# A change to a kernel

A Trainium2 kernel in raw Bass. Each change is traced through the code before it is run; then its result is given, and at the end why.

## The inputs

From the reference program:

~~~python
D_MODEL = 2048
BATCH = 1
SEQ = 256
DEPTH = 1
MLA_HEADS = 8
MLA_NOPE = 128
MLA_ROPE = 64
MLA_V = 128
KV_RANK = 512
ROPE_THETA = 10000.0
MLA_WIDTH = MLA_HEADS * MLA_V
DIFF_HEADS = 8
DIFF_QK = 64
DIFF_V = 2 * DIFF_QK
DIFF_WIDTH = DIFF_HEADS * DIFF_V
Q_BLOCK = 128
EPS = 1e-6
NEG_INF = -1e30
SPLITS = (
    MLA_HEADS * (MLA_NOPE + MLA_ROPE),
    KV_RANK,
    MLA_ROPE,
    DIFF_HEADS * 2 * DIFF_QK,
    DIFF_HEADS * 2 * DIFF_QK,
    DIFF_WIDTH,
    MLA_WIDTH,
    DIFF_WIDTH,
    D_MODEL,
    D_MODEL,
)
IN_WIDTH = sum(SPLITS)
kernel_name = "hybrid_mla_diffattn_gated_block"
_drawn_inputs = setup_inputs
def setup_inputs(seed: int = 0) -> dict:
    key = jax.random.key(seed)
    ks = jax.random.split(key, 20)
    f32 = jnp.float32
    def w(k, shape, fan_in, mult=1.0):
        return jax.random.normal(k, shape, f32) * (mult * fan_in ** -0.5)
    def gain(k, shape):
        return 1.0 + 0.02 * jax.random.normal(k, shape, f32)
    x = jax.random.normal(ks[0], (BATCH, SEQ, D_MODEL), f32)
    c = jax.random.normal(ks[1], (BATCH, D_MODEL), f32)
    positions = jnp.broadcast_to(jnp.arange(SEQ, dtype=jnp.int32)[None, :], (BATCH, SEQ))
    return {
        "x": x,
        "c": c,
        "positions": positions,
        "w_ada": w(ks[2], (DEPTH, D_MODEL, 3 * D_MODEL), D_MODEL, 0.2),
        "b_ada": 0.01 * jax.random.normal(ks[3], (DEPTH, 3 * D_MODEL), f32),
        "g_pre": gain(ks[4], (DEPTH, D_MODEL)),
        "w_in": w(ks[5], (DEPTH, D_MODEL, IN_WIDTH), D_MODEL),
        "g_kv": gain(ks[6], (DEPTH, KV_RANK)),
        "w_ukv": w(ks[7], (DEPTH, KV_RANK, MLA_HEADS * (MLA_NOPE + MLA_V)), KV_RANK),
        "lambda_q1": 0.1 * jax.random.normal(ks[8], (DEPTH, DIFF_QK), f32),
        "lambda_k1": 0.1 * jax.random.normal(ks[9], (DEPTH, DIFF_QK), f32),
        "lambda_q2": 0.1 * jax.random.normal(ks[10], (DEPTH, DIFF_QK), f32),
        "lambda_k2": 0.1 * jax.random.normal(ks[11], (DEPTH, DIFF_QK), f32),
        "g_subln": gain(ks[12], (DEPTH, DIFF_V)),
        "w_o_mla": w(ks[13], (DEPTH, MLA_WIDTH, D_MODEL), MLA_WIDTH),
        "w_o_diff": w(ks[14], (DEPTH, DIFF_WIDTH, D_MODEL), DIFF_WIDTH),
        "w_out": w(ks[15], (DEPTH, D_MODEL, D_MODEL), D_MODEL),
        "g_post": gain(ks[16], (DEPTH, D_MODEL)),
    }
def setup_inputs(seed=0):
    import zlib
    import numpy as np
    out = dict(_drawn_inputs(seed))
    spreads = {}
    factors = {'b_ada': 4.638,
     'g_pre': 8.0,
     'g_kv': 8.0,
     'lambda_q1': 3.606,
     'lambda_k1': 193.784,
     'lambda_q2': 200.0,
     'g_subln': 143.095,
     'g_post': 80.458,
     'lambda_k2': 3.066}
    for name, (base, spread) in spreads.items():
        noise = np.random.default_rng([zlib.crc32(name.encode()), seed]).standard_normal(out[name].shape)
        drawn = base * np.exp(spread * noise) if base else spread * noise
        out[name] = __import__('jax').numpy.asarray(drawn.astype(out[name].dtype))
    for name, factor in factors.items():
        out[name] = (out[name] * factor).astype(out[name].dtype)
    return out
~~~

## The kernel

This version passes the check below. Parts that the changes do not touch are left out, as marked.

~~~python
from contextlib import ExitStack
import math
import concourse.bass as bass
from concourse import mybir
F32 = mybir.dt.float32
F32R = mybir.dt.float32r
BF16 = mybir.dt.bfloat16
I32 = mybir.dt.int32
ALU = mybir.AluOpType
ACT = mybir.ActivationFunctionType
AX_X = mybir.AxisListType.X
P = 128
D = 2048
SEQ = 256
TOK = SEQ // P
KT = D // P
CH = 512
HEADS = 8
NOPE = 128
ROPE = 64
HALF = ROPE // 2
QH = NOPE + ROPE
# ... lines 23 to 31 left out
RING = 4
# ... lines 33 to 45 left out
def make_jobs():
    jobs = [("kr", 0), ("gate", 1), ("vd", 0), ("gate", 2), ("vd", 1), ("gate", 3)]
    jobs += [("ukv", i) for i in range(4)]
    jobs += [("qd", 0), ("qd", 1), ("kd", 0), ("kd", 1)]
    for n in range(4):
        jobs += [("mm", n), ("wom", n)]
    for n in range(4):
        jobs += [("md", n), ("wod", n)]
    jobs += [("wout", n) for n in range(4)]
    return jobs
TURN = "turn"
PERIODS = [
# ... lines 58 to 73 stand in the diff
    EARLY_PAIRS[job] = EARLY_PAIRS.get(job, 0) + len(pairs)
FIRST_ON_PE = {(7, 1)}
POOL_PART = [()] * 8
OUT_PARTS = [(t, slice(c, c + CH)) for t in range(TOK) for c in range(0, D, CH)]
OUT_PARTS[-1:] = [(TOK - 1, slice(c, c + CH // 2)) for c in (D - CH, D - CH // 2)]
LAST_GROUP = 3
PIECES_OF = {"kr": 1, "ukv": 2, "wom": 4, "wod": 4}
def hybrid_block(nc, x, c, positions, w_ada, b_ada, g_pre, w_in, g_kv, w_ukv,
# ... lines 82 to 85 left out
    visit_end = []
    first_part = []
    sum_before = {}
# ... lines 89 to 106 left out
    for a, (kind, n) in enumerate(make_jobs(), start=2):
# ... lines 108 to 113 left out
    NP = len(pieces)
# ... lines 115 to 119 left out
    def early_bank(v):
        return 4 + 2 * (v % 2)
# ... lines 122 to 132 left out
    act_after = {p: [] for p in range(-1, NP)}
    dve_after = {p: [] for p in range(-1, NP)}
    with ExitStack() as ctx:
# ... lines 136 to 155 left out
        w_hi, w_lo = w_both[:, :, 0, :], w_both[:, :, 1, :]
# ... lines 157 to 191 left out
        q_tok = sb("q_tok", [P, TOK, HEADS * QH], F32, r_b)
# ... lines 193 to 206 left out
        stage = sb("stage", [P, TOK, CH], F32)
# ... lines 208 to 218 left out
        ident = sb("ident", [P, P], F32)
# ... lines 220 to 247 left out
        ps = ctx.enter_context(nc.psum_tensor("ps", [P, 8, CH], F32))
        def sem(name):
            return ctx.enter_context(nc.semaphore(name))
        raw_in = [sem(f"raw_in{i}") for i in range(RING)]
        ada_in = [sem(f"ada_in{i}") for i in range(ADA_RING)]
        gate_in = [sem(f"gate_in{i}") for i in range(2)]
        hi_done, lo_done, lo_pool, piece_used = sem("hi_done"), sem("lo_done"), sem("lo_pool"), sem("piece_used")
# ... lines 255 to 264 left out
        ada_used, ada_joined, ada_turned, ada_read, mod_ready = (
            sem("ada_used"), sem("ada_joined"), sem("ada_turned"), sem("ada_read"), sem("mod_ready"))
        gain_base_ready = sem("gain_base_ready")
        h_full_ready, h_hi_ready, h_lo_ready = sem("h_full_ready"), sem("h_hi_ready"), sem("h_lo_ready")
# ... lines 269 to 284 left out
            sem("x_again_in"), sem("out_ready"), sem("out_done"))
        y_made = sem("y_made")
        y_squared = [sem(f"y_squared{t}") for t in range(TOK)]
        yg_ready = sem("yg_ready")
# ... lines 289 to 295 stand in the diff
        block = ctx.enter_context(nc.Block())
        by_dve = [a for a in range(2, 2 + len(make_jobs())) if pieces[start[a]][1] in ("vd", "gate", "wom", "wod")]
        by_act = [a for a in range(2 + len(make_jobs())) if a not in by_dve]
        def dve_reads(kind, n):
            return by_dve.index(acc_of[kind, n]) + 1
        def wait_lo(eng, p):
            if p in POOL_LO:
                eng.wait_ge(lo_pool, POOL_LO.index(p) + 1)
# ... lines 304 to 316 stand in the diff
            elif pieces[start[a]][1] == "wout":
                eng.wait_ge(yg_ready, TOK * (pieces[start[a]][2] + 1))
            else:
                eng.wait_ge(acc_read_act, by_act.index(a) + 1)
        MLA0 = last_piece("ukv", 0) + 6
        DIFF0 = first_piece("mm", 0) + 4
        mla_at = [(MLA0 + 4 * h, MLA0 + 4 * h + 4, MLA0 + 4 * h + 6, MLA0 + 4 * h + 8) for h in range(HEADS)]
        diff_at = [(DIFF0 + 5 * h, DIFF0 + 5 * h + 5, DIFF0 + 5 * h + 7, DIFF0 + 5 * h + 10) for h in range(HEADS)]
        G_QN, G_CKV, G_QR, G_KR, G_KN, G_D = 0, 4, 6, 8, 9, 13
# ... lines 326 to 328 left out
        def group_bank(g):
            return 4 + g % 4 if g < G_KN else 5
        turn_at = {j: place for place, j in sum_before.items()}
        ada_after = {}
# ... lines 333 to 339 stand in the diff
        def turn_visits(j):
            return sum(end < turn_at[j] for end in visit_end)
        def turn_bank(j):
            return early_bank(turn_visits(j))
        first_use = {}
        for p in range(PH1):
            first_use.setdefault(pieces[p][3], p)
        acc_of_group = lambda j: ada_acc if j % 2 == 0 else ada_acc2
        ada_slot = lambda n: ada_rings[n % ADA_RING // 4][:, n % 4, :, :, :]
        GATE0 = first_piece("ukv", 2) + 2
        gate_row_at = [GATE0 + r * 5 // 8 for r in range(4 * KT)]
# ... lines 351 to 353 left out
        for r, place in enumerate(gate_row_at):
            gate_rows_on.setdefault(place, []).append(r)
        POST0 = first_piece("mm", 0) + 14
        @block.sync
        def _(sp):
            for t in range(TOK):
                sp.dma_start(x_tok[:, t, :], x[0, t * P:(t + 1) * P, :]).then_inc(x_in[t], 16)
            def load_ada(j, q):
                n = j * (KT // 2) + q
                if n >= ADA_RING:
                    sp.wait_ge(ada_used, n - ADA_RING + 1)
# ... lines 365 to 395 left out
            def load_piece(p, kind, n, i):
                if p >= RING:
                    wait_lo(sp, p - RING)
                dst = w_raw[:, p % RING, :]
                dst = dst.rearrange("p (t n) -> p t n", n=ROPE if kind == "kr" else CH)
                sp.dma_start(dst, piece_source(kind, n, i)).then_inc(raw_in[p % RING], 16)
# ... lines 402 to 404 left out
            for p, (a, kind, n, i, first, last) in enumerate(pieces):
# ... lines 406 to 423 left out
                if kind == "wout" and n >= 1 and i % 2 == 0 and n < 3:
                    part = (n - 1) * 4 + i // 2
                    t, half = part // 4, slice(part % 4 * CH, (part % 4 + 1) * CH)
                    sp.wait_ge(piece_used, last_piece("md", 3) + 1)
                    sp.dma_start(x_again[:, t, half], x[0, t * P:(t + 1) * P, half]).then_inc(x_again_in, 16)
            for k, (t, part) in enumerate(OUT_PARTS):
                sp.wait_ge(out_ready, k + 1)
                sp.dma_start(out[0, t * P:(t + 1) * P, part], yg[:, t, part]).then_inc(out_done, 16)
            sp.wait_ge(out_done, 16 * len(OUT_PARTS))
        @block.gpsimd
        def _(pool):
            nc.gpsimd.memset(ident[:, :], 0.0).then_inc(pool_step, 1)
# ... lines 436 to 446 left out
            def inverse_root(k, need, count, width):
                pool.wait_ge(need, count)
                nc.gpsimd.tensor_scalar(variance[:, k, :], sumsq[:, k, :], 1.0 / width, EPS,
                                        ALU.mult, ALU.add).then_inc(var_ready, 1)
# ... lines 451 to 453 left out
            for t in range(TOK):
                pool.wait_ge(x_sq, t + 1)
                nc.gpsimd.tensor_scalar(variance[:, R_X, t:t + 1], sumsq[:, R_X, t:t + 1], 1.0 / D, EPS,
                                        ALU.mult, ALU.add).then_inc(x_var, 1)
# ... lines 458 to 476 left out
            def head_root(h):
# ... lines 478 to 480 left out
                nc.gpsimd.tensor_scalar(variance[:, k, :], sumsq[:, k, :], 1.0 / P, EPS * SQ_SCALE ** 2,
                                        ALU.mult, ALU.add).then_inc(var_ready, 1)
# ... lines 483 to 491 left out
            for t in range(TOK):
                pool.wait_ge(y_sums, 1)
                pool.wait_ge(y_squared[t], 4)
                nc.gpsimd.tensor_scalar(variance[:, R_Y, t:t + 1], y_sq[:, t, 3:4], 1.0 / D, sumsq[:, R_Y, t:t + 1],
                                        ALU.mult, ALU.add).then_inc(var_ready, 1)
# ... lines 497 to 500 left out
        def act_copy_group(g, dst):
            def run(eng):
                eng.wait_ge(tr_made, g + 1)
                act.copy(dst, ps[:, group_bank(g), 0:dst_size(dst)]).then_inc(tr_copied, 1)
# ... lines 505 to 515 left out
        def act_read(a, body):
            def run(eng):
                eng.wait_ge(piece_used, end[a] + 1)
                body(eng, banks(a)).then_inc(acc_read_act, 1)
            return run
        def read_q(n):
            def body(eng, b):
                eng.wait_ge(ada_used, (KT // 2) ** 2)
# ... lines 524 to 527 left out
        def square_ckv(eng):
            wait_visit(eng, LAST_VISIT["ckv", 0])
            eng.wait_ge(h_hi_ready, KT // 2 - 1)
            for t in range(TOK):
                ins = act.activation(act_junk[:, t, :], stage[:, t, :], ACT.Square, accum_out=sumsq[:, R_CKV, t:t + 1])
            ins.then_inc(ckv_sq, 1)
        def read_kr(eng, b):
            return act.copy(kr_raw[:, :], ps[:, b, 0:SEQ])
        def act_silu(n):
            def run(eng):
                if n == 0:
                    wait_all_visits(eng)
                    eng.wait_ge(ada_used, (KT // 2) ** 2)
                else:
                    eng.wait_ge(acc_read_dve, dve_reads("gate", n))
                act.activation(silu_gate[:, n // 2, :, n % 2 * CH:(n % 2 + 1) * CH], gate_part_sum[:, n, :, :],
                               ACT.Silu).then_inc(silu_ready, 1)
            return run
        def part_sum(job):
            kind, n = job
# ... lines 548 to 555 stand in the diff
                if n >= 2:
                    eng.wait_ge(tr_made, G_KN + n - 1)
                else:
                    eng.wait_ge(tr_made, G_CKV + 2)
                for t in range(TOK):
                    both = ps[:, b + t, :].rearrange("p (h w d) -> p h w d", h=2, w=2)
                    act.copy(stage[:, t, (n % 2) * 256:(n % 2) * 256 + 256].rearrange("p (h d) -> p h d", h=2),
                             both[:, :, 0, :])
                    ins = act.copy(v_mla[:, t, 2 * n:2 * n + 2, :], both[:, :, 1, :])
# ... lines 565 to 613 left out
        def act_copy_probs(m):
            def run(eng):
                eng.wait_ge(pT_made, m + 1)
                if m >= 1:
                    eng.wait_ge(pv_done, m)
                act.copy(probsT[:, :], ps[:, 6, 0:KEYS]).then_inc(pT_copied, 1)
            return run
        def act_o_hi(m):
            def run(eng):
                eng.wait_ge(oT_made, m + 1)
                scale = 1.0 if m < HEADS else cols[:, NVEC:NVEC + 1]
                act.activation(o_hi[:, m, :], ps[:, 7, SEQ:2 * SEQ], ACT.Copy, scale=scale).then_inc(o_hi_ready, 1)
            return run
        def act_gate_row(n):
            def run(eng):
                rows = slice(n * P // 4, (n + 1) * P // 4)
                eng.wait_ge(gate_summed, n + 1)
                act.copy(gate_rows[rows, :], ps[rows, 6, :]).then_inc(gate_copied, 1)
            return run
        def act_m_hi(n):
            def run(eng):
                eng.wait_ge(mT_made, n + 1)
                act.copy(m_hi[:, 4 * n:4 * n + 4, :], ps[:, 4:6, :]).then_inc(m_hi_ready, 1)
            return run
        def read_y(n):
            def body(eng):
                b = banks(acc_of["wout", n])
                for t in range(TOK):
                    if t == 0:
                        eng.wait_ge(y_made, n + 1)
                    else:
                        eng.wait_ge(piece_used, end[acc_of["wout", n]] + 1)
# ... lines 646 to 649 left out
        act_junk = sb("act_junk", [P, TOK, CH], F32, r_o_hi)
        def sin_cos(eng):
            eng.wait_ge(angles_ready, 1)
            act.activation(sin[:, :, :].rearrange("p t i -> p (t i)"), angle[:, 3, :], ACT.Sin)
            act.activation(cos[:, :, :].rearrange("p t i -> p (t i)"), angle[:, 4, :], ACT.Sin).then_inc(cossin_ready, 1)
        act_after[PH1 - 1].append(sin_cos)
        for n in range(2):
# ... lines 657 to 664 stand in the diff
        for n in range(4):
            act_after[last_piece("ukv", n) + 3].append(act_read(acc_of["ukv", n], read_ukv(n)))
        for k, (kind, n) in enumerate((("qd", 0), ("qd", 1), ("kd", 0), ("kd", 1))):
            act_after[last_piece(kind, n) + 3].append(act_read(acc_of[kind, n], read_qk(k)))
        for h in range(HEADS):
            s, t, v, g = mla_at[h]
            act_after[s + 5].append(act_exps(h))
            act_after[t + 4].append(act_copy_probs(h))
            act_after[g + 4].append(act_o_hi(h))
            s, t, v, g = diff_at[h]
            act_after[s + 6].append(act_exps(HEADS + h))
            act_after[t + 4].append(act_copy_probs(HEADS + h))
            act_after[g + 4].append(act_o_hi(HEADS + h))
        for n in range(4):
            act_after[last_piece("mm", n) + 5].append(act_read(acc_of["mm", n], read_sigmoid(n)))
# ... lines 680 to 691 left out
        for k, (kind, n) in enumerate((("qd", 0), ("qd", 1), ("kd", 0), ("kd", 1))):
            for g in range(2):
                group_at[G_D + 2 * k + g] = (last_piece(kind, n) + 2 + 2 * g, last_piece(kind, n) + 5 + 2 * g)
        for g in range(N_GROUPS):
            at_pe, at_act = group_at[g]
            if g < G_CKV:
                dst = qnT[:, 2 * g:2 * g + 2, :]
            elif G_QR <= g < G_KR:
                dst = qrT[:, 2 * (g - G_QR):2 * (g - G_QR) + 2, :]
# ... lines 701 to 707 left out
            elif g < G_D:
                dst = knT[:, 2 * (g - G_KN):2 * (g - G_KN) + 2, :]
            else:
                k = g - G_D
                dst = (qdT if k < 4 else kdT)[:, 2 * (k % 4):2 * (k % 4) + 2, :]
# ... lines 713 to 718 left out
        def _(eng):
# ... lines 720 to 740 left out
            def sum_mod(j):
# ... lines 742 to 745 left out
                ins.then_inc(ada_read, 1)
            def make_h(j):
                eng.wait_ge(ada_read, j)
# ... lines 749 to 762 left out
                else:
                    eng.wait_ge(h_lo_ready, j - 1)
# ... lines 765 to 769 left out
            for p, (a, kind, n, i, first, last) in enumerate(pieces):
                eng.wait_ge(raw_in[p % RING], 16 * (p // RING + 1))
                if p >= RING:
                    eng.wait_ge(piece_used, p - RING + 1)
                if kind == "kr":
                    act.copy(kr_half(p, 0), kr_raw_piece(p)).then_inc(hi_done, 1)
                else:
                    act.copy(w_hi[:, p % RING, :], w_raw[:, p % RING, :]).then_inc(hi_done, 1)
                for work in act_after[p]:
                    work(eng)
                if p == 0:
                    make_first_h()
                if p in h_after:
# ... lines 783 to 788 stand in the diff
            steps[0] += 1
            ins.then_inc(dve_step, 1)
            eng.wait_ge(dve_step, steps[0])
        def dve_rope(t, src, dst, heads):
            def run(eng):
                c_ = cos[:, t:t + 1, :].to_broadcast([P, heads, HALF])
                s_ = sin[:, t:t + 1, :].to_broadcast([P, heads, HALF])
                a, b = rot_a[:, 0:heads, :], rot_b[:, 0:heads, :]
                x1, x2 = src[:, :, 0:HALF], src[:, :, HALF:ROPE]
                dve.tensor_tensor(a, x1, c_, ALU.mult)
                link(eng, dve.tensor_tensor(b, x2, s_, ALU.mult))
                link(eng, dve.tensor_tensor(dst[:, :, 0:HALF], a, b, ALU.subtract))
                dve.tensor_tensor(a, x2, c_, ALU.mult)
                link(eng, dve.tensor_tensor(b, x1, s_, ALU.mult))
                link(eng, dve.tensor_tensor(dst[:, :, HALF:ROPE], a, b, ALU.add))
            return run
        def q_rope(t):
            def run(eng):
                if t == 0:
                    eng.wait_ge(acc_read_act, 2)
                    wait_visit(eng, LAST_VISIT["q", 2])
                    eng.wait_ge(cossin_ready, 1)
                src = q_tok[:, t, :].rearrange("p (h d) -> p h d", d=QH)[:, :, NOPE:QH]
                dve_rope(t, src, qr_tok[:, t, :, :], HEADS)(eng)
            return run
        def join_kr(eng):
# ... lines 815 to 818 left out
            dve.tensor_tensor(kr_tok[:, :, :], kr_tok[:, :, :], parts[:, :, 0, :], ALU.add).then_inc(kr_ready, 1)
# ... lines 820 to 846 left out
        def mla_max(h):
            def run(eng):
                eng.wait_ge(scores_ready, h + 1)
                diagonal = ps[:, 4, 0:2 * SEQ].rearrange("p (b n) -> p b n", b=2)[:, :, 0:P]
                link(eng, dve.tensor_tensor(diagonal, diagonal, causal[:, :].unsqueeze(1).to_broadcast([P, 2, P]), ALU.add))
                dve.reduce_max(maxes[:, h % 2, 0:1], ps[:, 4, 0:P], AX_X)
                link(eng, dve.reduce_max(maxes[:, h % 2, 1:2], ps[:, 4, P:KEYS], AX_X))
                if h >= 2:
                    eng.wait_ge(exps_done, h - 1)
# ... lines 856 to 875 stand in the diff
                eng.wait_ge(piece_used, end[a] + 1)
                wait_all_visits(eng)
                part = part_sum(job)
                dst = part if job[0] == "gate" else v_diff[:, :, job[1] * CH:(job[1] + 1) * CH]
                dve.tensor_tensor(dst, part, ps[:, banks(a):banks(a) + TOK, :], ALU.add).then_inc(acc_read_dve, 1)
            return run
        def mla_out(h):
            def run(eng):
                eng.wait_ge(pv_done, h + 1)
                link(eng, dve.reciprocal(recip[:, h % 2, 0:2], sums[:, h % 2, 0:2]))
                if h == 0:
                    eng.wait_ge(silu_ready, 4)
                if h >= 1:
                    eng.wait_ge(oT_made, h)
                for t in range(TOK):
                    ins = dve.scalar_tensor_tensor(
                        out=o_gated[:, t, :], in0=ps[:, 7, t * P:(t + 1) * P], scalar=recip[:, h % 2, t:t + 1],
                        in1=silu_gate[:, 0, t, h * P:(h + 1) * P], op0=ALU.mult, op1=ALU.mult)
                ins.then_inc(o_gated_ready, 1)
            return run
        def dve_o_lo(m):
            def run(eng):
                src = ps[:, 7, SEQ:2 * SEQ]
                eng.wait_ge(o_hi_ready, m + 1)
                if m < HEADS:
                    ins = dve.tensor_tensor(o_lo[:, m, :], src, o_hi[:, m, :].bitcast(F32), ALU.subtract)
                else:
                    ins = dve.scalar_tensor_tensor(out=o_lo[:, m, :], in0=src, scalar=cols[:, NVEC:NVEC + 1],
                                                   in1=o_hi[:, m, :].bitcast(F32), op0=ALU.mult, op1=ALU.subtract)
                ins.then_inc(o_lo_ready, 1)
            return run
        def diff_scores(h):
            m = HEADS + h
            def run(eng):
                if m % 2 == h % 2 and m >= 2:
                    eng.wait_ge(pT_made, m - 1)
                eng.wait_ge(scores_ready, m + 1)
                dst = probs[:, m % 2, :, :]
                link(eng, dve.scalar_tensor_tensor(
                    out=dst, in0=dist[:, :].unsqueeze(1).to_broadcast([P, 2, KEYS]),
                    scalar=-SLOPES[h] / DIFF_SCALE, in1=ps[:, 4:6, 0:KEYS], op0=ALU.mult, op1=ALU.add))
                dve.tensor_reduce(maxes[:, m % 2, 0:2], dst[:, :, 0:P], AX_X, ALU.max).then_inc(scores_read, 1)
                link(eng, dve.tensor_reduce(maxes[:, m % 2, 2:4], dst[:, :, P:KEYS], AX_X, ALU.max))
                by_map = lambda x: x[:, m % 2, :].rearrange("p (b w) -> p b w", w=2)
                dve.scalar_tensor_tensor(out=by_map(neg_max), in0=by_map(maxes), scalar=-DIFF_SCALE,
                                         in1=first_shift.unsqueeze(1).to_broadcast([P, 2, 2]),
                                         op0=ALU.mult, op1=ALU.add).then_inc(max_ready, 1)
# ... lines 923 to 925 left out
            def run(eng):
                eng.wait_ge(exps_done, m + 1)
                link(eng, dve.reciprocal(recip[:, m % 2, :], sums[:, m % 2, :]))
                by_map = lambda x, w: x[:, m % 2, :].rearrange("p (b w) -> p b w", w=2)[:, :, w]
                dve.tensor_scalar(first_scale[:, m % 2, 0, :], by_map(recip, 0), SQ_SCALE, None, ALU.mult)
                dve.tensor_copy(first_scale[:, m % 2, 1, :], by_map(recip, 0))
                link(eng, dve.scalar_tensor_tensor(out=ratio[:, m % 2, :], in0=by_map(recip, 1), scalar=neg_lam[:, 0:1],
                                                   in1=by_map(sums, 0), op0=ALU.mult, op1=ALU.mult))
                for b, (lo, hi) in enumerate(((0, P), (P, KEYS))):
                    ins = dve.scalar_tensor_tensor(
                        out=probs[:, m % 2, 0, lo:hi], in0=probs[:, m % 2, 1, lo:hi], scalar=ratio[:, m % 2, b:b + 1],
                        in1=probs[:, m % 2, 0, lo:hi], op0=ALU.mult, op1=ALU.add)
                ins.then_inc(weights_ready, 1)
            return run
        def head_squares(h):
            def run(eng):
                eng.wait_ge(pv_done, HEADS + h + 1)
                for t in range(TOK):
                    ins = dve.tensor_scalar(tmp[:, t * P:(t + 1) * P], ps[:, 7, t * P:(t + 1) * P],
                                            first_scale[:, h % 2, 0, t:t + 1], SQ_CLAMP, ALU.mult, ALU.min)
                link(eng, ins)
                for t in range(TOK):
                    part = tmp[:, t * P:(t + 1) * P]
                    ins = dve.scalar_tensor_tensor(out=tmp[:, SEQ + t * P:SEQ + (t + 1) * P], in0=part, scalar=-SQ_CLAMP,
                                                   in1=part, op0=ALU.max, op1=ALU.mult,
                                                   accum_out=sumsq[:, R_HEAD + h, t:t + 1])
                ins.then_inc(head_sq, 1)
            return run
        def diff_out(h):
            def run(eng):
                eng.wait_ge(rstd_ready, R_HEAD + h)
                eng.wait_ge(oT_made, HEADS + h)
                for t in range(TOK):
                    ins = dve.scalar_tensor_tensor(
                        out=o_gated[:, t, :], in0=ps[:, 7, t * P:(t + 1) * P], scalar=rstd[:, R_HEAD + h, t:t + 1],
                        in1=silu_gate[:, 1, t, h * P:(h + 1) * P], op0=ALU.mult, op1=ALU.mult)
                ins.then_inc(o_gated_ready, 1)
            return run
        def merge_mla(n):
            def run(eng):
                a = acc_of["wom", n]
                eng.wait_ge(piece_used, end[a] + 1)
                eng.wait_ge(acc_read_act, by_act.index(acc_of["mm", n]) + 1)
                for t in range(TOK):
                    ins = dve.tensor_tensor(merged[:, t, n * CH:(n + 1) * CH], ps[:, banks(a) + t, :],
                                            stage[:, t, :], ALU.mult)
                ins.then_inc(acc_read_dve, 1)
            return run
        def merge_diff(n):
            def run(eng):
                a = acc_of["wod", n]
                eng.wait_ge(piece_used, end[a] + 1)
                eng.wait_ge(acc_read_act, by_act.index(acc_of["md", n]) + 1)
                for t in range(TOK):
                    link(eng, dve.tensor_tensor(stage[:, t, :], ps[:, banks(a) + t, :], stage[:, t, :], ALU.mult))
                    part = merged[:, t, n * CH:(n + 1) * CH]
                    link(eng, dve.tensor_tensor(part, part, stage[:, t, :], ALU.add))
                dve.memset(gain_tmp[:, 0:1], 0.0).then_inc(acc_read_dve, 1)
            return run
        def dve_m_lo(n):
            def run(eng):
                eng.wait_ge(m_hi_ready, n + 1)
                dve.tensor_tensor(m_lo[:, 4 * n:4 * n + 4, :].rearrange("p (b k) s -> p b (k s)", b=2), ps[:, 4:6, :],
                                  m_hi[:, 4 * n:4 * n + 4, :].rearrange("p (b k) s -> p b (k s)", b=2).bitcast(F32),
                                  ALU.subtract).then_inc(m_lo_ready, 1)
            return run
        def add_rows(eng, acc, src, cc, fresh, last, signal):
            if fresh:
                ins = dve.tensor_scalar(acc, src, cc, None, ALU.mult)
            else:
                eng.wait_ge(*last)
# ... lines 997 to 999 left out
            def run(eng):
                n, k, t = r // KT, r // 2, r % 2
                eng.wait_ge(gate_in[k % 2], 16 * (k // 2 + 1))
                if r == 0:
                    eng.wait_ge(ada_turned, KT // 2)
                if r % KT == 0 and n >= 2:
                    eng.wait_ge(gate_summed, n - 1)
                add_rows(eng, ada_acc[:, n % 2, :], gate_ring[:, k % 2, t * CH:(t + 1) * CH],
                         cols[:, V_C + r % KT:V_C + r % KT + 1], r % KT == 0, (gate_used, r), gate_used)
            return run
        def gate_finish(eng):
            eng.wait_ge(gate_copied, 4)
            eng.wait_ge(bias_in, 16 * 8)
            link(eng, dve.tensor_tensor(gate_rows[:, :], gate_rows[:, :], bias_gain[:, 0, :], ALU.add))
            dve.tensor_tensor(gate_rows[:, :], gate_rows[:, :], bias_gain[:, 1, :], ALU.mult).then_inc(gg_ready, 1)
        def y_gain(n, tiles):
            def run(eng):
                a = acc_of["wout", n]
                if n == 0:
                    eng.wait_ge(post_in, 16 * 16)
                    eng.wait_ge(piece_used, last_piece("md", 3) + 1)
                for t in tiles:
                    eng.wait_ge(y_squared[t], n + 1)
                    ins = dve.tensor_tensor(yg[:, t, n * CH:(n + 1) * CH], ps[:, banks(a) + t, :],
# ... lines 1024 to 1031 stand in the diff
                dve_after[end[a] + 2].append(add_late(job))
        dve_after[PH1 + 4].append(scale_ckv)
        dve_after[PH1 + 5].append(q_rope(0))
        dve_after[PH1 + 5].append(join_kr)
        dve_after[PH1 + 6].append(q_rope(1))
        dve_after[PH1 + 7].append(kr_rope)
        dve_after[group_at[G_CKV][1]].append(dve_ckv_lo)
        for h in range(HEADS):
            s, t, v, g = mla_at[h]
            dve_after[s + 4].append(mla_max(h))
            dve_after[v + 4].append(mla_out(h))
            dve_after[g + 4].append(dve_o_lo(h))
            s, t, v, g = diff_at[h]
            dve_after[g + 4].append(dve_o_lo(HEADS + h))
            dve_after[v + 4].append(head_squares(h))
# ... lines 1047 to 1061 left out
        def _(eng):
            def ada_part(j, q):
# ... lines 1064 to 1067 left out
                acc = acc_of_group(j)
                joined = q == KT // 2 - 1
                if joined:
                    eng.wait_ge(ada_odd, n)
                    eng.wait_ge(ada_used, n)
                    dve.tensor_tensor(acc[:, 0, :], acc[:, 0, :], acc[:, 1, :], ALU.add).then_inc(ada_joined, 1)
# ... lines 1074 to 1093 left out
            def first_mod():
# ... lines 1095 to 1097 left out
                dve.tensor_tensor(mod_gain[:, 0:2], mod_gain[:, 0:2], cols[:, V_SCALE:V_SCALE + 2],
                                  ALU.add).then_inc(mod_first, 1)
            def make_first_h_lo():
# ... lines 1101 to 1103 left out
                for k in range(2):
                    dve.tensor_scalar(full[k], xnT[:, k, :], mod_gain[:, k:k + 1], mod_shift[:, k:k + 1], ALU.mult,
                                      ALU.add).then_inc(h_first_full, 1)
# ... lines 1107 to 1110 left out
            def make_h_lo(j):
                eng.wait_ge(h_full_ready, j)
                dve.tensor_tensor(h_lo[:, 2 * j:2 * j + 2, :].rearrange("p k s -> p (k s)"), stage[:, 0, :],
                                  h_hi[:, 2 * j:2 * j + 2, :].rearrange("p k s -> p (k s)").bitcast(F32),
                                  ALU.subtract).then_inc(h_lo_ready, 1)
# ... lines 1116 to 1147 left out
            def mix_products():
# ... lines 1149 to 1151 left out
                dve.tensor_reduce(lam_dot[:, :], lam_prod[:, :, :], AX_X, ALU.add).then_inc(lam_dots, 1)
# ... lines 1153 to 1172 left out
            def make_diag(t):
                eng.wait_ge(x_root, t + 1)
                dve.tensor_scalar(x_diag[:, t, :], ident[:, :], rstd[:, R_X, t:t + 1], None, ALU.mult).then_inc(diag_ready, 1)
# ... lines 1176 to 1188 left out
            for p, (a, kind, n, i, first, last) in enumerate(pieces):
# ... lines 1190 to 1201 left out
                elif p not in POOL_LO:
                    dve.tensor_tensor(w_lo[:, p % RING, :], w_raw[:, p % RING, :],
                                      w_hi[:, p % RING, :].bitcast(F32), ALU.subtract).then_inc(lo_done, 1)
# ... lines 1205 to 1222 left out
            dve.tensor_scalar(sumsq[:, R_Y, :], sumsq[:, R_Y, :], 1.0 / D, EPS, ALU.mult, ALU.add).then_inc(y_sums, 1)
            for t in range(TOK):
# ... lines 1225 to 1227 left out
                for tile, part in OUT_PARTS:
                    if tile == t:
                        dve.scalar_tensor_tensor(out=yg[:, t, part], in0=yg[:, t, part], scalar=rstd[:, R_Y, t:t + 1],
                                                 in1=x_again[:, t, part], op0=ALU.mult,
                                                 op1=ALU.add).then_inc(out_ready, 1)
        @block.tensor
        def _(pe):
            mm = nc.tensor.matmul
            tr = nc.tensor.transpose
            def turn_ada(j):
                pe.wait_ge(ada_used, (j + 1) * (KT // 2))
                if j >= 2:
                    pe.wait_ge(ada_read, j - 1)
                if turn_visits(j) >= 2:
# ... lines 1242 to 1248 stand in the diff
                    ins = mm(ps[:, 2, b:b + 1], lhsT=src(b), rhs=cc, start=first and b == 0, stop=False,
                             skip_group_check=True)
                return ins
            def keep_clock(count):
                for i in range(count):
                    mm(ps[:, 3, 0:P], lhsT=x_tok[:, 0, 0:P], rhs=x_diag[:, 0, :], start=True, stop=True)
# ... lines 1255 to 1261 left out
            def first_acc(t, done, first=False):
                pe.wait_ge(done, KT // 2)
                return first_sum(lambda b: ada_acc[:, t, b * P:(b + 1) * P], ones[:, 0:1], first)
            def group(g):
# ... lines 1266 to 1277 left out
                if G_KN <= g < G_D:
                    pe.wait_ge(acc_read_act, by_act.index(acc_of["ukv", g - G_KN]) + 1)
                if g >= G_D:
                    kind, n = (("qd", 0), ("qd", 1), ("kd", 0), ("kd", 1))[(g - G_D) // 2]
                    pe.wait_ge(acc_read_act, by_act.index(acc_of[kind, n]) + 1)
# ... lines 1283 to 1308 left out
            def mla_scores(h):
# ... lines 1310 to 1312 left out
                for t, (lo, keys) in enumerate(((0, P), (P, SEQ))):
                    q = slice(t * P, (t + 1) * P)
                    mm(ps[:, 4, lo:lo + keys], lhsT=qnT[:, h, q], rhs=knT[:, h, 0:keys], start=t == 0, stop=False,
                       skip_group_check=True)
# ... lines 1317 to 1344 left out
            def values(m):
# ... lines 1346 to 1349 left out
                if m == HEADS:
                    pe.wait_ge(acc_read_dve, dve_reads("vd", 1))
# ... lines 1352 to 1355 left out
                mm(ps[:, 7, P:2 * P], lhsT=probsT[:, 2 * P:3 * P], rhs=v(1), start=False, stop=True).then_inc(pv_done, 1)
# ... lines 1357 to 1372 left out
            def gate_sum(n):
# ... lines 1374 to 1378 left out
                turned = sum(at[1] <= gate_sum_at[n] for at in mla_at + diff_at)
                if turned:
                    pe.wait_ge(pT_copied, turned)
                mm(ps[:, 6, :], lhsT=ones[:, :], rhs=ada_acc[:, n % 2, :], start=True, stop=True).then_inc(gate_summed, 1)
            def turn_kr():
                pe.wait_ge(acc_read_act, by_act.index(acc_of["kr", 0]) + 1)
# ... lines 1385 to 1404 left out
            tr(ps[:, 7, 0:NVEC], vec_rows[0:NVEC, :], ident[0:NVEC, 0:NVEC]).then_inc(cols_T, 1)
            pe.wait_ge(cols_ready, 1)
            for g in range(KT // 2):
# ... lines 1408 to 1412 left out
                for b in range(4):
                    ins = mm(ps[:, bank, b * P:(b + 1) * P], lhsT=x_tok[:, t, (k + b) * P:(k + b + 1) * P],
# ... lines 1415 to 1420 left out
            first_acc(0, ada_used).then_inc(ada_turned, 1)
            keep_clock(6)
            for p, (a, kind, n, i, first, last) in enumerate(pieces[:NP - LAST_GROUP]):
                if p in sum_before:
                    turn_ada(sum_before[p])
                if p == 0:
                    pe.wait_ge(xT_copied, KT // 2)
                if kind == "early" and first:
# ... lines 1429 to 1435 stand in the diff
                if kind == "wom" and n == 0 and first:
                    pe.wait_ge(o_lo_ready, HEADS)
                if kind == "wod" and n == 0 and first:
                    pe.wait_ge(o_lo_ready, 2 * HEADS)
                if kind == "wout" and n == 0:
                    pe.wait_ge(m_lo_ready, i // 2 + 1)
                if first and a is not None and a >= 2:
# ... lines 1443 to 1448 left out
                b0 = early_bank(n) if kind == "early" else banks(a)
                wide, tiles = CH, 2
                s_hi, s_lo = {"ukv": (ckvT_hi, ckvT_lo), "wom": (o_hi, o_lo), "wod": (o_hi, o_lo),
                              "wout": (m_hi, m_lo)}.get(kind, (h_hi, h_lo))
                if kind == "kr":
                    o = ps[:, b0, 0:SEQ]
                    for k in range(KT):
                        both = kr_slot(p)[:, k * P:(k + 1) * P]
                        mm(o, lhsT=both, rhs=h_hi[:, k, :], start=k == 0, stop=False)
                        ins = mm(o, lhsT=both, rhs=h_lo[:, k, :], start=False, stop=k == KT - 1)
                    tiles = 0
# ... lines 1460 to 1465 stand in the diff
                            pe.wait_ge(h_first_hi, r + 1)
                        elif r == 0:
                            pe.wait_ge(h_hi_ready, i)
                    elif r == 0:
# ... lines 1470 to 1476 stand in the diff
                    elif r == 0:
# ... lines 1478 to 1493 stand in the diff
                for work in pe_after[p]:
                    work()
            tail = list(range(NP - LAST_GROUP, NP))
            b0 = banks(pieces[-1][0])
            for t in range(TOK):
                q = slice(t * P, (t + 1) * P)
                for p in tail:
                    wait_lo(pe, p)
                    for r in range(2):
                        k = 2 * pieces[p][3] + r
                        hi, lo = (w[:, p % RING, r * CH:(r + 1) * CH] for w in (w_hi, w_lo))
                        mm(ps[:, b0 + t, :], lhsT=m_hi[:, k, q], rhs=hi, start=False, stop=False)
                        mm(ps[:, b0 + t, :], lhsT=m_hi[:, k, q], rhs=lo, start=False, stop=False)
                        ins = mm(ps[:, b0 + t, :], lhsT=m_lo[:, k, q], rhs=hi, start=False, stop=p == NP - 1 and r == 1)
                    if t == TOK - 1:
                        ins.then_inc(piece_used, 1)
# ... lines 1510 to 1530 left out
~~~

## The check

Each version is built for the chip and then run in the instruction-level simulator with its race detector on. The run must end, and the outputs must be finite and agree with the reference within bounds. A version can fail by a data race, a semaphore race, a deadlock, NaN or inf, wrong values, a read of memory that it has not written, or a refusal by the build. The simulator fills memory that was never written with NaN and refuses most reads of bytes that still belong to an earlier tile.

## Change 1, to the kernel above

~~~diff
--- before.py
+++ after.py
@@ -58,16 +58,16 @@
     [(("vd", 0), (0,)), (("vd", 1), (0,)), 0, (("gate", 0), (0,)), (("gate", 1), (0,)), (("gate", 2), (0,)), TURN, 1,
      (("q", 2), (0,))],
     [(("ckv", 0), (0, 1)), 0, (("gate", 3), (0, 1)), (("vd", 0), (1,)), TURN, 1, (("vd", 1), (1,))],
-    [(("gate", 0), (1, 2)), 0, (("gate", 1), (1, 2)), TURN, 1, (("gate", 2), (1, 2))],
-    [(("vd", 0), (2, 3)), 0, (("vd", 1), (2, 3)), TURN, 1, (("q", 2), (1, 2, 3))],
-    [(("ckv", 0), (2, 3, 4)), 0, (("gate", 3), (2, 3, 4)), TURN, 1, (("gate", 0), (3, 4))],
+    [(("gate", 0), (1, 2)), 0, (("q", 2), (1,)), (("gate", 1), (1, 2)), TURN, 1, (("gate", 2), (1, 2))],
+    [(("vd", 0), (2, 3)), 0, (("vd", 1), (2, 3)), TURN, 1, (("gate", 3), (2, 3))],
+    [(("ckv", 0), (2, 3, 4)), 0, (("q", 2), (2, 3, 4)), TURN, 1, (("gate", 0), (3, 4))],
     [(("gate", 1), (3, 4, 5)), 0, (("gate", 2), (3, 4, 5)), TURN, 1, (("vd", 0), (4, 5))],
-    [(("vd", 1), (4, 5, 6)), 0, (("q", 2), (4, 5, 6)), TURN, 1, (("gate", 0), (5, 6))],
-    [(("ckv", 0), (5, 6, 7)), 0, (("q", 2), (7,)), 1, (("gate", 0), (7,))],
+    [(("vd", 1), (4, 5, 6)), 0, (("gate", 3), (4, 5)), TURN, 1, (("gate", 0), (5, 6))],
+    [(("ckv", 0), (5, 6, 7)), 0, (("q", 2), (5, 6, 7)), 1, (("gate", 0), (7,))],
 ]
 VISITS = [(j, *step) for j, period in enumerate(PERIODS) for step in period if isinstance(step, tuple)]
 OPENING = [v for v, visit in enumerate(VISITS) if visit[1] not in [w[1] for w in VISITS[:v]]]
-ADDING = [v for v in range(len(VISITS)) if v not in OPENING]
+SEEDED = [v for v in range(len(VISITS)) if v not in OPENING]
 LAST_VISIT = {visit[1]: v for v, visit in enumerate(VISITS)}
 EARLY_PAIRS = {}
 for _, job, pairs in VISITS:
@@ -289,7 +289,7 @@
         y_root = sem("y_root")
         y_sums, root_ready, head_root_ready = sem("y_sums"), sem("root_ready"), sem("head_root_ready")
         silu_ready = sem("silu_ready")
-        early_copied, early_added = sem("early_copied"), sem("early_added")
+        early_copied, early_seeded = sem("early_copied"), sem("early_seeded")
         kr_turned, kr_split, kr_ready = sem("kr_turned"), sem("kr_split"), sem("kr_ready")
         ada_odd = sem("ada_odd")
         dve_step, pool_step = sem("dve_step"), sem("pool_step")
@@ -304,13 +304,9 @@
             else:
                 eng.wait_ge(lo_done, p + 1 - sum(b < p for b in POOL_LO))
         def wait_visit(eng, v):
-            if v in OPENING:
-                eng.wait_ge(early_copied, OPENING.index(v) + 1)
-            else:
-                eng.wait_ge(early_added, ADDING.index(v) + 1)
+            eng.wait_ge(early_copied, v + 1)
         def wait_all_visits(eng):
-            eng.wait_ge(early_copied, len(OPENING))
-            eng.wait_ge(early_added, len(ADDING))
+            eng.wait_ge(early_copied, len(VISITS))
         def wait_acc_read(eng, a):
             if a in by_dve:
                 eng.wait_ge(acc_read_dve, by_dve.index(a) + 1)
@@ -333,7 +329,7 @@
         for j in range(1, KT // 2):
             begin = turn_at.get(j - 1, 0)
             for q in range(KT // 2):
-                place = min(q, turn_at[1] - 1) if j == 1 else begin + q * (turn_at[j] - begin) // (KT // 2)
+                place = min(q + 1, turn_at[1] - 1) if j == 1 else begin + q * (turn_at[j] - begin) // (KT // 2)
                 ada_after.setdefault(place, []).append((j, q))
         h_after = {place + 2: j for place, j in sum_before.items()}
         h_lo_before = {place + 3: j for place, j in sum_before.items()}
@@ -548,8 +544,25 @@
             return {"gate": gate_part_sum[:, n, :, :], "vd": vd_part[:, n % 2, :, :], "ckv": ckv_part[:, :, :], "q": q_part[:, :, :]}[kind]
         def act_early(v):
             def run(eng):
+                job = VISITS[v][1]
                 eng.wait_ge(piece_used, visit_end[v] + 1)
-                act.copy(part_sum(VISITS[v][1]), ps[:, early_bank(v):early_bank(v) + TOK, :]).then_inc(early_copied, 1)
+                dst = part_sum(job)
+                if v == LAST_VISIT["ckv", 0]:
+                    eng.wait_ge(h_lo_ready, KT // 2 - 1)
+                    dst = stage[:, :, :]
+                if v == LAST_VISIT["q", 2]:
+                    eng.wait_ge(ada_used, (KT // 2) ** 2)
+                    dst = q_tok[:, :, 2 * CH:3 * CH]
+                act.copy(dst, ps[:, early_bank(v):early_bank(v) + TOK, :]).then_inc(early_copied, 1)
+            return run
+        def act_seed(v):
+            def run(eng):
+                turned = [j for j in turn_at if turn_visits(j) == v]
+                wait_visit(eng, v - 2)
+                if turned:
+                    eng.wait_ge(ada_read, turned[0])
+                wait_visit(eng, max(w for w in range(v) if VISITS[w][1] == VISITS[v][1]))
+                act.copy(ps[:, early_bank(v):early_bank(v) + TOK, :], part_sum(VISITS[v][1])).then_inc(early_seeded, 1)
             return run
         def read_ukv(n):
             def body(eng, b):
@@ -657,8 +670,13 @@
             act_after[PH1 + n].append(act_read(n, read_q(n)))
         act_after[PH1 + 3].append(act_read(acc_of["kr", 0], read_kr))
         act_after[visit_end[LAST_VISIT["ckv", 0]] + 4].append(square_ckv)
-        for v in OPENING:
+        sum_after = {}
+        for v in range(len(VISITS)):
             act_after[visit_end[v] + 2].append(act_early(v))
+            then = v + 2
+            if then in SEEDED:
+                turned = [turn_at[j] for j in turn_at if turn_visits(j) == then]
+                (sum_after.setdefault(turned[0], []) if turned else act_after[visit_end[v] + 2]).append(act_seed(then))
         act_after[last_piece("gate", 1) + 4].append(act_silu(0))
         for n in (1, 2, 3):
             act_after[last_piece("gate", n) + 4].append(act_silu(n))
@@ -783,6 +801,8 @@
                     make_h(h_after[p])
                 if p - 1 in sum_before:
                     sum_mod(sum_before[p - 1])
+                    for work in sum_after.get(p - 1, ()):
+                        work(eng)
         dve = nc.vector
         steps = [0]
         def link(eng, ins):
@@ -856,20 +876,6 @@
                 dve.tensor_scalar(neg_max[:, h % 2, 0:2], maxes[:, h % 2, 0:2], -MLA_SCALE, None,
                                   ALU.mult).then_inc(max_ready, 1)
             return run
-        def add_early(v):
-            def run(eng):
-                job = VISITS[v][1]
-                wait_visit(eng, max(w for w in range(v) if VISITS[w][1] == job))
-                eng.wait_ge(piece_used, visit_end[v] + 1)
-                part = dst = part_sum(job)
-                if v == LAST_VISIT["ckv", 0]:
-                    eng.wait_ge(h_lo_ready, KT // 2 - 1)
-                    dst = stage[:, :, :]
-                if v == LAST_VISIT["q", 2]:
-                    eng.wait_ge(ada_used, (KT // 2) ** 2)
-                    dst = q_tok[:, :, 2 * CH:3 * CH]
-                dve.tensor_tensor(dst, part, ps[:, early_bank(v):early_bank(v) + TOK, :], ALU.add).then_inc(early_added, 1)
-            return run
         def add_late(job):
             def run(eng):
                 a = acc_of[job]
@@ -1024,8 +1030,6 @@
                                             post_gain[:, n * CH:(n + 1) * CH], ALU.mult)
                     ins.then_inc(yg_ready, 1)
             return run
-        for v in ADDING:
-            dve_after[visit_end[v] + 2].append(add_early(v))
         for a in by_dve:
             job = pieces[start[a]][1:3]
             if job[0] in ("vd", "gate"):
@@ -1242,7 +1246,8 @@
                     wait_visit(pe, turn_visits(j) - 2)
                 acc = acc_of_group(j)
                 for b in range(4):
-                    ins = tr(ps[:, turn_bank(j), b * P:(b + 1) * P], acc[:, 0, b * P:(b + 1) * P], ident[:, :])
+                    ins = mm(ps[:, turn_bank(j), b * P:(b + 1) * P], lhsT=acc[:, 0, b * P:(b + 1) * P], rhs=ident[:, :],
+                             start=b == 0, stop=b == 3, is_transpose=True, skip_group_check=True)
                 ins.then_inc(ada_turned, 1)
             def first_sum(src, cc, first):
                 for b in range(4):
@@ -1429,7 +1434,9 @@
                     turns = sum(place <= p for place in sum_before)
                     if turns:
                         pe.wait_ge(ada_read, turns)
-                    if n >= 2:
+                    if n in SEEDED:
+                        pe.wait_ge(early_seeded, SEEDED.index(n) + 1)
+                    elif n >= 2:
                         wait_visit(pe, n - 2)
                 if kind == "ukv" and n == 0 and first:
                     pe.wait_ge(ckv_lo, 2)
@@ -1460,6 +1467,7 @@
                 order = [(r, t) for r in range(tiles) for t in range(TOK)]
                 if kind == "wout" and last:
                     order.sort(key=lambda rt: rt[1])
+                opening = first and not (kind == "early" and n in SEEDED)
                 for w, r in [(w, r) for w in (w_hi, w_lo) for r in range(tiles)] if opens else ():
                     if w is w_hi:
                         if p == 0:
@@ -1470,7 +1478,8 @@
                         wait_lo(pe, p)
                     for t in range(TOK):
                         mm(ps[:, b0 + t, :], lhsT=h_hi[:, 2 * i + r, t * P:(t + 1) * P],
-                           rhs=w[:, p % RING, r * CH:(r + 1) * CH], start=first and r == 0 and w is w_hi, stop=False)
+                           rhs=w[:, p % RING, r * CH:(r + 1) * CH], start=opening and r == 0 and w is w_hi, stop=False,
+                           skip_group_check=kind == "early")
                 for r in range(tiles if opens else 0):
                     if p == 0:
                         pe.wait_ge(h_first_lo, r + 1)
@@ -1478,16 +1487,18 @@
                         pe.wait_ge(h_lo_ready, i)
                     for t in range(TOK):
                         ins = mm(ps[:, b0 + t, :], lhsT=h_lo[:, 2 * i + r, t * P:(t + 1) * P],
-                                 rhs=w_hi[:, p % RING, r * CH:(r + 1) * CH], start=False, stop=last and r == 1)
+                                 rhs=w_hi[:, p % RING, r * CH:(r + 1) * CH], start=False, stop=last and r == 1,
+                                 skip_group_check=kind == "early")
                 for r, t in () if opens else order:
                     k = 2 * i + r + (HEADS if kind == "wod" else 0)
                     hi = w_hi[:, p % RING, r * wide:(r + 1) * wide]
                     lo = w_lo[:, p % RING, r * wide:(r + 1) * wide]
                     o = ps[:, b0 + t, 0:wide]
                     q = slice(t * P, (t + 1) * P)
-                    mm(o, lhsT=s_hi[:, k, q], rhs=hi, start=first and r == 0, stop=False)
-                    mm(o, lhsT=s_hi[:, k, q], rhs=lo, start=False, stop=False)
-                    ins = mm(o, lhsT=s_lo[:, k, q], rhs=hi, start=False, stop=last and r == tiles - 1)
+                    mm(o, lhsT=s_hi[:, k, q], rhs=hi, start=opening and r == 0, stop=False, skip_group_check=kind == "early")
+                    mm(o, lhsT=s_hi[:, k, q], rhs=lo, start=False, stop=False, skip_group_check=kind == "early")
+                    ins = mm(o, lhsT=s_lo[:, k, q], rhs=hi, start=False, stop=last and r == tiles - 1,
+                             skip_group_check=kind == "early")
                     if kind == "wout" and last and (r, t) == (tiles - 1, 0):
                         ins.then_inc(y_made, 1)
                 ins.then_inc(piece_used, 1)
~~~

### Trace

1. Hunks in order.
   - `PERIODS`: moves q2 and gate3 pairs. `ADDING` becomes `SEEDED`.
   - `early_added` becomes `early_seeded`.
   - `wait_visit` and `wait_all_visits` count only `early_copied`.
   - `ada_after` for j == 1 uses `q + 1`.
   - `act_early` takes over the final destinations `stage` and `q_tok`. New `act_seed` has ScalarE write banks 4-5 or 6-7.
   - Scheduling: `act_early` runs for every visit, and seeds go to `act_after` or the new `sum_after`.
   - The ACT loop runs `sum_after` after `sum_mod`.
   - `add_early` and its scheduling are removed from DVE.
   - `turn_ada` uses matmuls with `is_transpose=True`, with start on b == 0 only.
   - PE waits on `early_seeded`. `opening` replaces `first` in the start flags, and the group check is skipped for early visits.

2. Visit numbers.
   - Period 0: v0 vd0, v1 vd1, v2 gate0, v3 gate1, v4 gate2, TURN, v5 q2.
   - Period 1: v6 ckv, v7 gate3, v8 vd0, TURN, v9 vd1.
   - Period 2: v10 gate0, v11 q2, v12 gate1, TURN, v13 gate2.
   - Period 3: v14, v15, TURN, v16. Period 4: v17, v18, TURN, v19. Period 5: v20, v21, TURN, v22. Period 6: v23, v24, TURN, v25. Period 7: v26, v27, v28.
   - OPENING is 0..7 and SEEDED is 8..28, so `SEEDED.index(8)` = 0, of 9 is 1, of 10 is 2.

3. Do the moved pairs still cover each job? q2 has 0, 1, 2-4, 5-7, all eight. ckv has 0-7. gate3 has 0-1, 2-3, 4-5, six against five before, and `EARLY_PAIRS` counts them. No visit uses a pair above its period number, so h for it can exist. Closed.

4. Does matmul accumulation onto a ScalarE seed work? The Trainium skill's PSUM page says ScalarE writes leave the written bits alone, and a matmul without start adds where the bit is set. Bank pair 4-5 for v8 was fully written by v6, whose start set all 512 columns, so its bits are set. `opening` is False for v8, so they stay set and the seed is added to. Closed for untouched banks.

5. What of a bank used by a turn? `turn_bank(2)` = `early_bank(9)` = 6. The b == 0 transpose clears the whole bank's bits. b = 1..3 write the remaining 384 columns with clear bits, so they overwrite and set them. The operands are fp32, for which the page says the bit is set. All 512 columns end set, and bank 7 keeps v7's bits. Closed. ScalarE writes fp32 to PSUM, which is legal.

6. Do the seed's own waits deadlock on ACT? Seed(9) waits `early_copied` for visit 7 (8), `ada_read` >= 2, and visit 1. `sum_mod(2)` is issued just before it through `sum_after`, and `act_early(7)` earlier. The same-job predecessors are always at least three visits back (v28 gate0 follows v25), so their copies are already issued. No cycle.

7. Is `early_seeded` incremented in visit order? PE waits `early_seeded, SEEDED.index(n) + 1`, which is a plain count, so seeds must issue as 8, 9, 10. The placements in `for v in range(len(VISITS))` are run by hand. Lines 89-106, which fill `sum_before`, are left out. The list order and `turn_visits` (`end < turn_at[j]`) place turn 2 after v8's end. Let T be its place, with v8 ending at T - 1.
   - v = 6: then = 8, not turned. `act_seed(8)` is in `act_after[visit_end[6] + 2]`. v7 (two pieces), a q piece and v8 lie between, so it comes well before T.
   - v = 7: then = 9, turned (`turn_visits(2)` = 9). It goes to `sum_after[T]`.
   - v = 8: then = 10, not turned. It goes to `act_after[T - 1 + 2]` = `act_after[T + 1]`, after `act_early(8)`.

8. The ACT loop at p = T + 1 first runs `for work in act_after[p]`, which is `act_early(8)` then `act_seed(10)`. Only later does `if p - 1 in sum_before` run `sum_mod(2)` and then `sum_after.get(p - 1)`, which is `act_seed(9)`. The real order is seed 8, seed 10, seed 9. `act_seed(10)` waits only for `early_copied` 9 and for visit 2, both met by then, so it neither blocks nor defers. If T were one piece later, seed 10 would be earlier still, so the inversion stands.

9. What does PE see? For v9's first piece it waits `ada_read` >= 2 and `early_seeded` >= 2. Counts: seed 8 gives 1, seed 10 gives 2, `sum_mod(2)` brings `ada_read` to 2, and seed 9 gives 3. PE is therefore released once `sum_mod(2)` completes, without seed 9. Both then target `early_bank(9)`, banks 6-7, all partitions. ScalarE writes vd1's partial sum while PE writes matmul output there.

10. Does another wait order them? The piece's `wait_lo` depends on `hi_done` for T + 1, issued before `act_after[T + 1]`. The printed h waits run only where `opens` holds, and pair 1 is opened by a piece before v9's. `ada_read` comes from the instruction ahead of seed 9. None follows seed 9, and nothing makes seed 9 wait for v9's matmuls: its waits name visits 7 and 1 and the turn. The pair is unordered both ways. The PSUM page also says accesses by two engines to one bank and quadrant collide.

11. The middle turns repeat it. v12 ends just before turn 3, so seed 14 enters `act_after` at place + 1 ahead of seed 13 in `sum_after`. v13's wait for 6 is met by 8, 10, 9, 11, 12, 14. At the last turn, seed 26 precedes seed 25 alike. The final v28 has no turn and is in order.

12. Is it a semaphore race instead? All `early_seeded` increments issue from one ACT queue in strict FIFO order, so each count belongs to a definite increment. The wait is met by the wrong seed, not by an ambiguous one. Removed DVE adds: their reads of PSUM moved to `act_early`, whose `piece_used` wait remains. Closed.

13. Weighing: the unordered PSUM write in v9 exists on every schedule, and comes before any wrong output could be compared. If timing let values survive, the race detector would still have both accesses with no ordering chain. The forecast is a data race on banks 6-7 between `act_seed(9)` and the v9 matmuls.

Verdict before the run: it fails with a data race (chance of passing: 6 in 100).

### Result

The version failed with a data race.

~~~text
PsumBankConflict: PSUM bank conflict (core 0): Activation WRITE(ps) and the earlier PE WRITE(ps) both use PSUM bank 6, partitions 0-31, and nothing orders them: the earlier instruction is PE instruction #244 and engine Activation is only synchronized with PE instructions through #229.
Prior Instruction I-4433 :  PE Matmult out=[dt.float32@ps_set+3072:[[4096, 128], [1, 512]]] in=[dt.float32r@w_both_55_set+6144:[[8192, 128], [1, 512]], dt.float32r@h_lo_57_set+512:[[4096, 128], [1, 128]]] start_tensor_calc=False stop_tensor_calc=False tile_size=(128, 128) tile_position=(0, 0) 
Current Instruction I-1236 : ACT TensorCopy wait:S[early_copied]>=2 out=[dt.float32@ps_set+3072:[[4096, 128], [1, 1024]]] in=[dt.float32@vd_part_107_set+1024:[[2048, 128], [1, 1024]]]  update:S[early_seeded]++1
~~~

## Trying a fix

Steps 7 to 9 found this. The ACT copy with `early_copied` >= 2 is `act_seed(9)`; offset 3072 is bank 6. Seed 10 filled its count, freeing PE's write to banks 6-7. Seed 10 must follow seed 9, likewise after each later turn.

~~~diff
--- before.py
+++ after.py
@@ -676,5 +676,5 @@
             then = v + 2
             if then in SEEDED:
-                turned = [turn_at[j] for j in turn_at if turn_visits(j) == then]
+                turned = [turn_at[j] for j in turn_at if turn_visits(j) in (then - 1, then)]
                 (sum_after.setdefault(turned[0], []) if turned else act_after[visit_end[v] + 2]).append(act_seed(then))
         act_after[last_piece("gate", 1) + 4].append(act_silu(0))
~~~

Seeds 9 and 10 now share one `sum_after` list in that order, as do 13 and 14 through 25 and 26, so each count names its own seed. `act_early(8)` ends by place + 1, before that list runs, and `visit_end[9] + 2` is later, so seed 11 follows without a deadlock. The remaining risk is a hidden fault in the written bits after the transposes, or in a left-out line. Chance of passing: 82 in 100.

The patched version passed the check.

The run confirms that the patched order passes; the patched version was not run on a chip. The patch cures the fault: seeds now issue in visit order, so the wait of 2 names seed 9. It gives up issuing seed 10, and likewise 14, 17, 20, 23 and 26, ahead of the turn's `sum_mod`, which their own banks did not need. No run tested the later pairs alone.

## Why change 1 failed

The rule comes from the code: where one engine's compute instructions each raise a semaphore by 1, a count names an increment by its issue position, so the number that the consumer waits for must be at least that position. `SEEDED.index(n) + 1` is a visit position, and it serves only while seeds are issued in visit order.

Before the change the adds all went to `dve_after[visit_end[v] + 2]`, one rule that kept visit order, and they only read PSUM.

A chip could be harmed: by the Trainium skill's PSUM page, engines that access one bank and quadrant at the same time raise an error, and a colliding ScalarE write is mostly dropped. A late seed could also overwrite sums. The chip case is not run.

The trace in hindsight. The forecast was right. Step 8 decided it with "The real order is seed 8, seed 10, seed 9", and step 9 carried it to PE's wait of 2. Recounting gives the same visit numbers, 0 to 28, with seeds 8 to 28, and the nearest same-job predecessor is three visits back.

Step 7 took the place of turn 2 from the list order because the lines filling `sum_before` are left out. Step 11's later inversions were not reached by the failing run; the condition in the patched version puts both seeds around each of those turns in one list.

Steps 8 and 9 are the deciding steps, and they hold.

To carry over. When producers on one queue signal a shared counter and the consumer waits on a position in a list, list the real issue order through every place that emits a producer, hooks in different parts of the same loop pass included, and compare it with the list.
